# Regrouping the S5 stage's eight channel groups by row half when they are assigned to PSUM banks (kernel-tap and output matmuls)

A Trainium2 kernel in Tile, reviewed for correctness before it was run.

## The reference

~~~python
import math
import jax, jax.numpy as jnp
from jax import lax
import numpy as np
D_MODEL = 1024
BATCH = 1
SEQ = 1024
DEPTH = 1
BRANCH_WIDTH = D_MODEL // 2
N_BRANCH = 3
S5_WIDTH = BRANCH_WIDTH
S5_GROUP = 16
S5_GROUPS = S5_WIDTH // S5_GROUP
S5_STATE = 64
S5_DT_MIN = 0.001
S5_DT_MAX = 0.1
LRU_WIDTH = BRANCH_WIDTH
LRU_HEADS = 8
LRU_HEAD_DIM = LRU_WIDTH // LRU_HEADS
LRU_C = 8.0
LRU_A_MIN = 0.9
LRU_A_MAX = 0.999
CONV_WIDTH = 4
FOX_HEAD_DIM = 64
FOX_HEADS = BRANCH_WIDTH // FOX_HEAD_DIM
FOX_WIDTH = FOX_HEADS * FOX_HEAD_DIM
FOX_FORGET_BIAS = 3.0
Q_BLOCK = 128
FFN_HIDDEN = ((8 * D_MODEL + 3 * 256 - 1) // (3 * 256)) * 256
ALPHA = (2.0 * DEPTH) ** 0.25
BETA = (8.0 * DEPTH) ** -0.25
LN_EPS = 1e-5
IN_SIZES = (S5_WIDTH, LRU_WIDTH, LRU_WIDTH, FOX_WIDTH, FOX_WIDTH, FOX_WIDTH, FOX_HEADS, N_BRANCH * D_MODEL)
IN_TOTAL = sum(IN_SIZES)
kernel_name = "hybrid_s5_rglru_fox_deepnorm"
def _layer_norm(x, g, b):
    x32 = x.astype(jnp.float32)
    mu = jnp.mean(x32, axis=-1, keepdims=True)
    var = jnp.mean(jnp.square(x32 - mu), axis=-1, keepdims=True)
    y = (x32 - mu) * lax.rsqrt(var + LN_EPS) * g.astype(jnp.float32) + b.astype(jnp.float32)
    return y.astype(x.dtype)
def _linear_scan(a, b):
    def combine(left, right):
        a_l, b_l = left
        a_r, b_r = right
        return a_r * a_l, a_r * b_l + b_r
    _, h = lax.associative_scan(combine, (a, b), axis=1)
    return h
def _s5_branch(u, a_re, a_im, log_dt, b_re, b_im, c_re, c_im, d_skip, w_glu, b_glu):
    bsz, L, _ = u.shape
    f32 = jnp.float32
    ug = u.astype(f32).reshape(bsz, L, S5_GROUPS, S5_GROUP)
    lam = lax.complex(a_re.astype(f32), a_im.astype(f32))
    dt = jnp.exp(log_dt.astype(f32))[:, None]
    lam_bar = jnp.exp(lam * dt)
    b_c = lax.complex(b_re.astype(f32), b_im.astype(f32))
    b_bar = ((lam_bar - 1.0) / lam)[:, :, None] * b_c
    bu = jnp.einsum('blgc,gpc->blgp', ug.astype(jnp.complex64), b_bar)
    h = _linear_scan(jnp.broadcast_to(lam_bar, bu.shape), bu)
    c_c = lax.complex(c_re.astype(f32), c_im.astype(f32))
    y = jnp.einsum('blgp,gcp->blgc', h, c_c).real + d_skip.astype(f32).reshape(S5_GROUPS, S5_GROUP) * ug
    y = jax.nn.gelu(y.reshape(bsz, L, S5_WIDTH))
    y = y * jax.nn.sigmoid(y @ w_glu.astype(f32) + b_glu.astype(f32))
    return y.astype(u.dtype)
def _rglru_branch(xb, gate, conv_w, conv_b, w_a, b_a, w_x, b_x, lam):
    bsz, L, _ = xb.shape
    f32 = jnp.float32
    xp = jnp.pad(xb, ((0, 0), (CONV_WIDTH - 1, 0), (0, 0)))
    xc = conv_b + sum(conv_w[k] * xp[:, k:k + L] for k in range(CONV_WIDTH))
    xh = xc.reshape(bsz, L, LRU_HEADS, LRU_HEAD_DIM)
    r = jax.nn.sigmoid(jnp.einsum('blhi,hij->blhj', xh, w_a) + b_a).astype(f32)
    i = jax.nn.sigmoid(jnp.einsum('blhi,hij->blhj', xh, w_x) + b_x).astype(f32)
    log_a = -LRU_C * jax.nn.softplus(-lam.astype(f32).reshape(LRU_HEADS, LRU_HEAD_DIM)) * r
    a = jnp.exp(log_a)
    mult = jnp.sqrt(-jnp.expm1(2.0 * log_a))
    h = _linear_scan(a, mult * (i * xh.astype(f32)))
    y = jax.nn.gelu(gate.astype(f32)) * h.reshape(bsz, L, LRU_WIDTH)
    return y.astype(xb.dtype)
def _fox_branch(q, k, v, fg_logit, b_f):
    bsz, L, _ = q.shape
    f32 = jnp.float32
    q = q.reshape(bsz, L, FOX_HEADS, FOX_HEAD_DIM)
    k = k.reshape(bsz, L, FOX_HEADS, FOX_HEAD_DIM)
    v = v.reshape(bsz, L, FOX_HEADS, FOX_HEAD_DIM)
    log_f = jax.nn.log_sigmoid((fg_logit + b_f).astype(f32))
    cum = jnp.cumsum(log_f, axis=1).transpose(0, 2, 1)
    kpos = jnp.arange(L)
    scale = FOX_HEAD_DIM ** -0.5
    def one_block(blk):
        start = blk * Q_BLOCK
        qb = lax.dynamic_slice_in_dim(q, start, Q_BLOCK, axis=1)
        cq = lax.dynamic_slice_in_dim(cum, start, Q_BLOCK, axis=2)
        s = jnp.einsum('bqhd,bkhd->bhqk', qb, k).astype(f32) * scale
        s = s + cq[..., None] - cum[:, :, None, :]
        qpos = start + jnp.arange(Q_BLOCK)
        s = jnp.where(kpos[None, :] <= qpos[:, None], s, -jnp.inf)
        p = jax.nn.softmax(s, axis=-1)
        return jnp.einsum('bhqk,bkhd->bqhd', p.astype(v.dtype), v)
    out = lax.map(one_block, jnp.arange(L // Q_BLOCK))
    return out.transpose(1, 0, 2, 3, 4).reshape(bsz, L, FOX_WIDTH)
def setup_inputs(seed: int = 0) -> dict:
    key = jax.random.key(seed)
    ks = iter(jax.random.split(key, 40))
    f32 = jnp.float32
    def nrm(shape, scale):
        return scale * jax.random.normal(next(ks), shape, f32)
    n = jnp.arange(S5_STATE, dtype=f32)
    x = nrm((BATCH, SEQ, D_MODEL), 1.0)
    w_in = nrm((DEPTH, D_MODEL, IN_TOTAL), D_MODEL ** -0.5)
    b_f = FOX_FORGET_BIAS + nrm((DEPTH, FOX_HEADS), 0.1)
    b_gate = nrm((DEPTH, N_BRANCH * D_MODEL), 0.01)
    s5_a_re = -0.5 + nrm((DEPTH, S5_GROUPS, S5_STATE), 0.01)
    s5_a_im = math.pi * n + nrm((DEPTH, S5_GROUPS, S5_STATE), 0.01)
    s5_log_dt = jax.random.uniform(next(ks), (DEPTH, S5_GROUPS), f32, math.log(S5_DT_MIN), math.log(S5_DT_MAX))
    s5_b_re = nrm((DEPTH, S5_GROUPS, S5_STATE, S5_GROUP), (2 * S5_GROUP) ** -0.5)
    s5_b_im = nrm((DEPTH, S5_GROUPS, S5_STATE, S5_GROUP), (2 * S5_GROUP) ** -0.5)
    s5_c_re = nrm((DEPTH, S5_GROUPS, S5_GROUP, S5_STATE), (2 * S5_STATE) ** -0.5)
    s5_c_im = nrm((DEPTH, S5_GROUPS, S5_GROUP, S5_STATE), (2 * S5_STATE) ** -0.5)
    s5_d = nrm((DEPTH, S5_WIDTH), 1.0)
    s5_w_glu = nrm((DEPTH, S5_WIDTH, S5_WIDTH), S5_WIDTH ** -0.5)
    s5_b_glu = nrm((DEPTH, S5_WIDTH), 0.01)
    lru_conv_w = nrm((DEPTH, CONV_WIDTH, LRU_WIDTH), CONV_WIDTH ** -0.5)
    lru_conv_b = nrm((DEPTH, LRU_WIDTH), 0.01)
    lru_w_a = nrm((DEPTH, LRU_HEADS, LRU_HEAD_DIM, LRU_HEAD_DIM), LRU_HEAD_DIM ** -0.5)
    lru_b_a = nrm((DEPTH, LRU_HEADS, LRU_HEAD_DIM), 0.01)
    lru_w_x = nrm((DEPTH, LRU_HEADS, LRU_HEAD_DIM, LRU_HEAD_DIM), LRU_HEAD_DIM ** -0.5)
    lru_b_x = nrm((DEPTH, LRU_HEADS, LRU_HEAD_DIM), 0.01)
    a_c = jax.random.uniform(next(ks), (DEPTH, LRU_WIDTH), f32, LRU_A_MIN, LRU_A_MAX)
    sig = a_c ** (1.0 / LRU_C)
    lru_lambda = jnp.log(sig) - jnp.log1p(-sig)
    w_branch = nrm((DEPTH, N_BRANCH, BRANCH_WIDTH, D_MODEL), BRANCH_WIDTH ** -0.5)
    w_out = nrm((DEPTH, D_MODEL, D_MODEL), BETA * D_MODEL ** -0.5)
    ln1_g = 1.0 + nrm((DEPTH, D_MODEL), 0.01)
    ln1_b = nrm((DEPTH, D_MODEL), 0.01)
    w_ffn_gate = nrm((DEPTH, D_MODEL, FFN_HIDDEN), D_MODEL ** -0.5)
    w_ffn_up = nrm((DEPTH, D_MODEL, FFN_HIDDEN), D_MODEL ** -0.5)
    w_ffn_down = nrm((DEPTH, FFN_HIDDEN, D_MODEL), BETA * FFN_HIDDEN ** -0.5)
    ln2_g = 1.0 + nrm((DEPTH, D_MODEL), 0.01)
    ln2_b = nrm((DEPTH, D_MODEL), 0.01)
    return {"x": x, "w_in": w_in, "b_f": b_f, "b_gate": b_gate,
            "s5_a_re": s5_a_re, "s5_a_im": s5_a_im, "s5_log_dt": s5_log_dt,
            "s5_b_re": s5_b_re, "s5_b_im": s5_b_im, "s5_c_re": s5_c_re, "s5_c_im": s5_c_im,
            "s5_d": s5_d, "s5_w_glu": s5_w_glu, "s5_b_glu": s5_b_glu,
            "lru_conv_w": lru_conv_w, "lru_conv_b": lru_conv_b,
            "lru_w_a": lru_w_a, "lru_b_a": lru_b_a, "lru_w_x": lru_w_x, "lru_b_x": lru_b_x,
            "lru_lambda": lru_lambda, "w_branch": w_branch, "w_out": w_out,
            "ln1_g": ln1_g, "ln1_b": ln1_b,
            "w_ffn_gate": w_ffn_gate, "w_ffn_up": w_ffn_up, "w_ffn_down": w_ffn_down,
            "ln2_g": ln2_g, "ln2_b": ln2_b}
def reference(x, w_in, b_f, b_gate, s5_a_re, s5_a_im, s5_log_dt, s5_b_re, s5_b_im, s5_c_re, s5_c_im,
              s5_d, s5_w_glu, s5_b_glu, lru_conv_w, lru_conv_b, lru_w_a, lru_b_a, lru_w_x, lru_b_x,
              lru_lambda, w_branch, w_out, ln1_g, ln1_b, w_ffn_gate, w_ffn_up, w_ffn_down, ln2_g, ln2_b):
    split_at = np.cumsum(IN_SIZES)[:-1].tolist()
    bsz, L, _ = x.shape
    for l in range(DEPTH):
        z = x @ w_in[l]
        u_s5, x_lru, g_lru, q, k, v, fg, gate_logits = jnp.split(z, split_at, axis=-1)
        y_s5 = _s5_branch(u_s5, s5_a_re[l], s5_a_im[l], s5_log_dt[l], s5_b_re[l], s5_b_im[l],
                          s5_c_re[l], s5_c_im[l], s5_d[l], s5_w_glu[l], s5_b_glu[l])
        y_lru = _rglru_branch(x_lru, g_lru, lru_conv_w[l], lru_conv_b[l], lru_w_a[l], lru_b_a[l],
                              lru_w_x[l], lru_b_x[l], lru_lambda[l])
        y_fox = _fox_branch(q, k, v, fg, b_f[l])
        ys = jnp.stack([y_s5, y_lru, y_fox], axis=2)
        proj = jnp.einsum('blkc,kcd->blkd', ys, w_branch[l])
        gates = jax.nn.sigmoid(gate_logits + b_gate[l]).reshape(bsz, L, N_BRANCH, D_MODEL)
        mixed = jnp.sum(gates * proj, axis=2) @ w_out[l]
        x = _layer_norm(ALPHA * x + mixed, ln1_g[l], ln1_b[l])
        hid = jax.nn.silu(x @ w_ffn_gate[l]) * (x @ w_ffn_up[l])
        x = _layer_norm(ALPHA * x + hid @ w_ffn_down[l], ln2_g[l], ln2_b[l])
    return x
_first_inputs = setup_inputs
def setup_inputs(seed=0):
    import zlib
    import numpy as np
    out = dict(_first_inputs(seed))
    spreads = {}
    factors = {'b_f': 64.0,
     'b_gate': 64.0,
     's5_a_re': 64.0,
     's5_a_im': 64.0,
     's5_log_dt': 64.0,
     's5_b_re': 64.0,
     's5_b_im': 64.0,
     's5_c_re': 64.0,
     's5_c_im': 64.0,
     's5_b_glu': 64.0,
     'lru_conv_b': 6.043,
     'lru_b_a': 64.0,
     'lru_b_x': 64.0,
     'ln1_g': 24.099,
     'ln1_b': 23.692,
     'ln2_g': 29.994,
     'ln2_b': 32.058}
    for name, (base, spread) in spreads.items():
        noise = np.random.default_rng([zlib.crc32(name.encode()), seed]).standard_normal(out[name].shape)
        drawn = base * np.exp(spread * noise) if base else spread * noise
        out[name] = __import__('jax').numpy.asarray(drawn.astype(out[name].dtype))
    for name, factor in factors.items():
        out[name] = (out[name] * factor).astype(out[name].dtype)
    return out
_narrow_inputs = setup_inputs
def setup_inputs(seed=0):
    out = dict(_narrow_inputs(seed))
    wider = {'ln1_g': 4.63, 'ln1_b': 4.62, 'ln2_g': 6.17, 'ln2_b': 6.17}
    for name, times in wider.items():
        mean = out[name].mean()
        out[name] = (mean + times * (out[name] - mean)).astype(out[name].dtype)
    return out
_drawn_inputs = setup_inputs
def setup_inputs(seed=0):
    import zlib
    import numpy as np
    out = dict(_drawn_inputs(seed))
    spreads = {}
    factors = {}
    for name, (base, spread) in spreads.items():
        noise = np.random.default_rng([zlib.crc32(name.encode()), seed]).standard_normal(out[name].shape)
        drawn = base * np.exp(spread * noise) if base else spread * noise
        out[name] = __import__('jax').numpy.asarray(drawn.astype(out[name].dtype))
    for name, factor in factors.items():
        out[name] = (out[name] * factor).astype(out[name].dtype)
    return out
~~~

## The kernel before

This version failed with a data race:

~~~text
PsumBankConflict: PSUM bank conflict (core 0): PE WRITE(b1151_7128) and the earlier PE WRITE(b1151_7128) both use PSUM bank 3, partitions 0-31, and nothing orders them: the earlier instruction is PE instruction #4002 and engine PE is only synchronized with PE instructions through #3990. PSUM collision: two Tensor Engine matmuls from different row tiles (stationary operands at SBUF partitions 0 and 64, tiling mode 64x32) write the same PSUM bank quadrant (partitions 0-15 and 0-15) without ordering. The PE array runs different row tiles of one tiling mode concurrently; on trn2 this is NRT error 1004 (PSUM_COLLISION) at 4 or more fp32 columns per matmul and silently wrong sums at 1-2 columns. Order the two with a semaphore wait, or put them on different banks. (neuron-cc's scheduler fences such pairs, in a pass concourse does not run; Tile serializes the accesses to each PSUM bank.)
Prior Instruction I-7132 :  PE Matmult out=[dt.float32@b1151_7128_set+16:[[512, 16], [1, 112]]] in=[dt.float32@t1143_7095_set+512:[[1024, 64], [1, 112]], dt.float32@t1140_7072_set+320:[[512, 64], [1, 16]]] start_tensor_calc=False stop_tensor_calc=True tile_size=(64, 32) tile_position=(0, 0) 
Current Instruction I-7133 :  PE Matmult out=[dt.float32@b1151_7128_set+128:[[512, 16], [1, 16]]] in=[dt.float32@t1140_7072_set+32896:[[512, 64], [1, 16]], dt.float32@t1140_7072_set+33024:[[512, 64], [1, 16]]] start_tensor_calc=True stop_tensor_calc=False tile_size=(64, 32) tile_position=(64, 0) 
~~~

~~~python
import math
from contextlib import ExitStack
import numpy as np
import concourse.bass as bass
import concourse.tile as tile
from concourse import bacc, bass_utils, mybir
from concourse._compat import with_exitstack
from concourse.masks import make_identity
F32 = mybir.dt.float32
F32R = mybir.dt.float32r
I32 = mybir.dt.int32
AF = mybir.ActivationFunctionType
ALU = mybir.AluOpType
PSUM = bass.MemoryType.PSUM
DRAM = bass.MemoryType.DRAM
P = 128
S = 1024
D = 1024
NT = S // P
NK = D // P
BW = 512
NB = BW // P
HID = 2816
NH = HID // P
C_U, C_XL, C_GL, C_Q, C_K, C_V, C_F, C_G = 0, 512, 1024, 1536, 2048, 2560, 3072, 3080
HEADS = 8
GROUPS, STATES, GCH = 32, 64, 16
ALPHA = 2.0 ** 0.25
EPS = 1e-5
MAGIC = 12582912.0
MASKED = -1.0e30
NAMES = (
    "x", "w_in", "b_f", "b_gate", "s5_a_re", "s5_a_im", "s5_log_dt", "s5_b_re", "s5_b_im",
    "s5_c_re", "s5_c_im", "s5_d", "s5_w_glu", "s5_b_glu", "lru_conv_w", "lru_conv_b",
    "lru_w_a", "lru_b_a", "lru_w_x", "lru_b_x", "lru_lambda", "w_branch", "w_out",
    "ln1_g", "ln1_b", "w_ffn_gate", "w_ffn_up", "w_ffn_down", "ln2_g", "ln2_b",
)
@with_exitstack
def trunk(ctx: ExitStack, tc: tile.TileContext, A: dict, out: bass.AP, tap=None):
    nc = tc.nc
    PE, ACT, DVE, POOL, SP = nc.tensor, nc.scalar, nc.vector, nc.gpsimd, nc.sync
    const = ctx.enter_context(tc.tile_pool(name="const", bufs=1))
    sb = ctx.enter_context(tc.tile_pool(name="sb", bufs=1))
    psum = ctx.enter_context(tc.tile_pool(name="psum", bufs=1, space=PSUM))
    dram = ctx.enter_context(tc.tile_pool(name="dram", bufs=1, space=DRAM))
    early_stack = ExitStack()
    early = early_stack.enter_context(tc.tile_pool(name="early", bufs=1))
    SLOTS = {"x": 16, "y": 8, "t": 17, "ws": 2, "wh": 2, "wl": 2}
    count = [0]
    def new(tag, dt=F32, shape=(P, 1024)):
        count[0] += 1
        return sb.tile(list(shape), dt, name=f"{tag}{count[0]}", tag=tag, bufs=SLOTS[tag])
    def small(shape, dt=F32, name="c"):
        count[0] += 1
        return const.tile(list(shape), dt, name=f"{name}{count[0]}")
    def keep(shape, dt=F32, name="k"):
        count[0] += 1
        return early.tile(list(shape), dt, name=f"{name}{count[0]}")
    def scr_(shape, dt=F32):
        count[0] += 1
        return early.tile(list(shape), dt, name=f"sc{count[0]}", tag="sc", bufs=13)
    def bank(shape=(P, 512)):
        count[0] += 1
        return psum.tile(list(shape), F32, name=f"b{count[0]}", tag="b", bufs=6)
    def wide():
        count[0] += 1
        return psum.tile([P, 1024], F32, name=f"s{count[0]}", tag="s", bufs=1)
    def mm(o, a, b, first, last):
        PE.matmul(o, a, b, start=first, stop=last)
    def mm3(o, ah, al, bh, bl, first, last):
        mm(o, ah, bh, first, False)
        mm(o, ah, bl, False, False)
        mm(o, al, bh, False, last)
    def tt(e, o, a, b, op):
        return e.tensor_tensor(o, a, b, op)
    def ts(e, o, a, s1, op1, s2=None, op2=None):
        if op2 is None:
            return e.tensor_scalar(o, a, s1, None, op1)
        return e.tensor_scalar(o, a, s1, s2, op1, op2)
    def stt(o, a, s, b, op0, op1):
        return DVE.scalar_tensor_tensor(out=o, in0=a, scalar=s, in1=b, op0=op0, op1=op1)
    def split(src, hi, lo):
        ACT.copy(hi, src)
        tt(DVE, lo, src, hi.bitcast(F32), ALU.subtract)
    ident = small([P, P], name="ident")
    make_identity(nc, ident)
    ident_r = small([P, P], F32R, name="identr")
    DVE.tensor_copy(ident_r, ident)
    tri = scr_([P, P])
    POOL.memset(tri, 1.0)
    POOL.affine_select(tri, tri, pattern=[[1, P]], compare_op=ALU.is_ge, fill=0.0, base=0, channel_multiplier=-1)
    ones = scr_([P, P])
    POOL.memset(ones, 1.0)
    eps_t = small([P, 1], name="eps")
    POOL.memset(eps_t, EPS)
    XH = [[None] * 4 for _ in range(2)]
    XL = [[None] * 4 for _ in range(2)]
    def xh(h, k, c=slice(0, 512)):
        return XH[h][k // 2][:, k % 2, c]
    def xl(h, k, c=slice(0, 512)):
        return XL[h][k // 2][:, k % 2, c]
    def wcols(src, c0, n=P, kb=NK):
        st = new("ws", shape=(P, kb, n))
        SP.dma_start(st, src[:, c0 : c0 + n].rearrange("(k p) c -> p k c", p=P))
        hi, lo = new("wh", F32R, (P, kb, n)), new("wl", F32R, (P, kb, n))
        split(st, hi, lo)
        return hi, lo
    x_in = A["x"]
    for h in range(2):
        parts = []
        for j in range(4):
            tb = 4 * h + j
            xt = new("t")
            SP.dma_start(xt, x_in[tb * P : (tb + 1) * P, :])
            hi, lo = new("t", F32R), new("t", F32R)
            split(xt, hi, lo)
            parts.append((hi, lo))
        for kp in range(4):
            XH[h][kp] = new("x", F32R, (P, 2, 512))
            XL[h][kp] = new("x", F32R, (P, 2, 512))
            for kk in range(2):
                k = 2 * kp + kk
                pa, pb = bank(), bank()
                for j in range(4):
                    mm(pa[:, j * P : (j + 1) * P], parts[j][0][:, k * P : (k + 1) * P], ident_r, True, True)
                    mm(pb[:, j * P : (j + 1) * P], parts[j][1][:, k * P : (k + 1) * P], ident_r, True, True)
                ACT.copy(XH[h][kp][:, kk, :], pa)
                DVE.tensor_copy(XL[h][kp][:, kk, :], pb)
    w_in = A["w_in"]
    def zblock(c0, sink):
        hi, lo = wcols(w_in, c0)
        for h in range(2):
            ps = bank()
            for k in range(NK):
                mm3(ps, hi[:, k, :], lo[:, k, :], xh(h, k), xl(h, k), k == 0, k == NK - 1)
            sink(h, ps)
    rows = keep([92, P], name="rows")
    def put_rows(r, ap):
        SP.dma_start(rows[r : r + ap.shape[0], :], ap)
    put_rows(0, A["b_gate"].rearrange("(n p) -> n p", p=P))
    put_rows(24, A["lru_conv_w"].rearrange("k (n p) -> (k n) p", p=P))
    put_rows(40, A["lru_conv_b"].rearrange("(n p) -> n p", p=P))
    put_rows(44, A["lru_b_a"].rearrange("(n a) d -> n (a d)", a=2))
    put_rows(48, A["lru_b_x"].rearrange("(n a) d -> n (a d)", a=2))
    put_rows(52, A["lru_lambda"].rearrange("(n p) -> n p", p=P))
    put_rows(56, A["s5_b_glu"].rearrange("(n p) -> n p", p=P))
    put_rows(60, A["s5_a_re"].rearrange("(n a) d -> n (a d)", a=2))
    put_rows(76, A["s5_a_im"].rearrange("(n a) d -> n (a d)", a=2))
    pr = bank()
    PE.transpose(pr[:, 0:92], rows, ident[0:92, 0:92])
    cols = small([P, 92], name="cols")
    DVE.tensor_copy(cols, pr[:, 0:92])
    half = small([P, 60], name="half")
    ts(DVE, half, cols[:, 0:60], 0.5, ALU.mult)
    bf_b = keep([P, HEADS], name="bf")
    SP.dma_start(bf_b, A["b_f"].rearrange("(a h) -> a h", a=1).broadcast_to([P, HEADS]))
    def pexp(x, shape):
        f = lambda dt=F32: scr_(shape, dt)
        xc, kf, r, q, s, ki = f(), f(), f(), f(), f(), f(I32)
        ts(DVE, xc, x, -87.0, ALU.max, 88.5, ALU.min)
        ts(DVE, kf, xc, 1.4426950408889634, ALU.mult, MAGIC, ALU.add)
        ts(DVE, kf, kf, MAGIC, ALU.subtract)
        stt(r, kf, -0.693359375, xc, ALU.mult, ALU.add)
        stt(r, kf, 2.12194440e-4, r, ALU.mult, ALU.add)
        ts(DVE, q, r, 1.0 / 5040, ALU.mult)
        for n in (720, 120, 24, 6, 2, 1):
            stt(q, q, 1.0 / n, r, ALU.add, ALU.mult)
        ts(DVE, kf, kf, 127.0, ALU.add, 8388608.0, ALU.mult)
        DVE.tensor_copy(ki, kf)
        ts(DVE, s, x, -87.0, ALU.is_ge)
        tt(DVE, s, s, ki.bitcast(F32), ALU.mult)
        return q, s
    def log1p_unit(e, shape):
        f = lambda: scr_(shape)
        w, w2, p = f(), f(), f()
        ts(DVE, w, e, 2.0, ALU.add)
        DVE.reciprocal(w, w)
        tt(DVE, w, w, e, ALU.mult)
        tt(DVE, w2, w, w, ALU.mult)
        ts(DVE, p, w2, 2.0 / 17, ALU.mult)
        for n in (15, 13, 11, 9, 7, 5, 3):
            stt(p, p, 2.0 / n, w2, ALU.add, ALU.mult)
        stt(p, p, 2.0, w, ALU.add, ALU.mult)
        return p
    def softplus_neg(t, shape):
        na = scr_(shape)
        stt(na, t, -1.0, t, ALU.mult, ALU.min)
        q, s = pexp(na, shape)
        e = scr_(shape)
        stt(e, q, 1.0, s, ALU.add, ALU.mult)
        p = log1p_unit(e, shape)
        ts(DVE, na, t, 0.0, ALU.min)
        tt(DVE, p, p, na, ALU.subtract)
        return p
    fh, fl = keep([P, NK, HEADS], F32R, "fh"), keep([P, NK, HEADS], F32R, "fl")
    fst = keep([P, NK, HEADS], name="fst")
    SP.dma_start(fst, w_in[:, C_F : C_F + HEADS].rearrange("(k p) c -> p k c", p=P))
    split(fst, fh, fl)
    pf = bank()
    for tb in range(NT):
        h, c = tb // 4, slice((tb % 4) * P, (tb % 4 + 1) * P)
        for k in range(NK):
            mm3(pf[:, tb * HEADS : (tb + 1) * HEADS], xh(h, k, c), xl(h, k, c), fh[:, k, :], fl[:, k, :], k == 0, k == NK - 1)
    NF = NT * HEADS
    tf = scr_([P, NT, HEADS])
    tt(DVE, tf, pf[:, 0:NF].rearrange("p (t h) -> p t h", h=HEADS), bf_b.unsqueeze(1).broadcast_to([P, NT, HEADS]), ALU.add)
    spf = softplus_neg(tf.rearrange("p t h -> p (t h)"), [P, NF])
    before = scr_([P, NF])
    DVE.memset(before[:, 0:HEADS], 0.0)
    for tb in range(1, NT):
        a, b = (tb - 1) * HEADS, tb * HEADS
        tt(DVE, before[:, b : b + HEADS], before[:, a:b], spf[:, a:b], ALU.add)
    pcum = bank()
    mm(pcum[:, 0:NF], tri, spf, True, False)
    mm(pcum[:, 0:NF], ones, before, False, True)
    ck = keep([P, NF], name="ck")
    DVE.tensor_copy(ck, pcum[:, 0:NF])
    cq = keep([P, NF], name="cq")
    ts(DVE, cq, pcum[:, 0:NF], -1.0, ALU.mult)
    pct = bank()
    PE.transpose(pct[0:NF, 0:P], ck, ident)
    ckt = keep([NF, P], name="ckt")
    DVE.tensor_copy(ckt, pct[0:NF, 0:P])
    ck_d = dram.tile([NT, HEADS, P], F32, name="ck_d")
    SP.dma_start(ck_d.rearrange("t h p -> (t h) p"), ckt)
    if tap: tap("cum", cq)
    def attention(p, a, qk, k2, v, yt):
        hd = 2 * p + a
        qs, k1 = qk
        own = slice(64 * a, 64 * a + 64)
        nck = new("t")
        SP.dma_start(nck.rearrange("p (t c) -> p t c", t=NT), ck_d[:, hd, :].unsqueeze(0).broadcast_to([P, NT, P]))
        for i in range(NT):
            n = (i + 1) * P
            blk = slice(i * P, n)
            col = slice(i * HEADS + hd, i * HEADS + hd + 1)
            pt = new("t")
            ts(POOL, pt[:, 0:n], nck[:, 0:n], cq[:, col], ALU.add)
            POOL.affine_select(pt[:, blk], pt[:, blk], pattern=[[-1, P]], compare_op=ALU.is_ge, fill=MASKED, base=0, channel_multiplier=1)
            ps = wide()
            for c0 in range(0, n, 512):
                c = slice(c0, min(c0 + 512, n))
                mm(ps[:, c], qs[:, blk], k1[:, c], True, False)
                mm(ps[:, c], qs[own, blk], k2[own, c], False, True)
            m, nm, l, rl = [sb.tile([P, 1], F32, name=f"st{count[0]}_{e}", tag=f"st{e}", bufs=4) for e in range(4)]
            count[0] += 1
            DVE.tensor_tensor_reduce(out=pt[:, 0:n], in0=ps[:, 0:n], in1=pt[:, 0:n], scale=1.0, scalar=-3.0e38, op0=ALU.add, op1=ALU.max, accum_out=m)
            ts(DVE, nm, m, -1.0, ALU.mult)
            ACT.activation(pt[:, 0:n], pt[:, 0:n], AF.Exp, bias=nm, accum_out=l)
            DVE.reciprocal(rl, l)
            ph, pl = new("t", F32R), new("t", F32R)
            ACT.activation(ph[:, 0:n], pt[:, 0:n], AF.Copy, scale=rl)
            stt(pl[:, 0:n], pt[:, 0:n], rl, ph[:, 0:n].bitcast(F32), ALU.mult, ALU.subtract)
            po = bank()
            for k0 in range(0, i + 1, 4):
                ks = list(range(k0, min(k0 + 4, i + 1)))
                w = len(ks) * P
                ta, tb_ = bank(), bank()
                for j, k in enumerate(ks):
                    mm(ta[:, j * P : (j + 1) * P], ph[:, k * P : (k + 1) * P], ident_r, True, True)
                    mm(tb_[:, j * P : (j + 1) * P], pl[:, k * P : (k + 1) * P], ident_r, True, True)
                tr = new("t", F32R, (P, 2, 512))
                ACT.copy(tr[:, 0, 0:w], ta[:, 0:w])
                DVE.tensor_copy(tr[:, 1, 0:w], tb_[:, 0:w])
                for j, k in enumerate(ks):
                    for e in range(2):
                        mm(po[:, 0:P], v[k // 4][:, k % 4, a, :], tr[:, e, j * P : (j + 1) * P], k == 0 and e == 0, k == i and e == 1)
            half_o = sb.tile([64, P], F32, name=f"ho{count[0]}", tag="ho", bufs=2)
            ACT.copy(half_o, po[64:P, 0:P])
            tt(DVE, yt[own, blk], po[0:64, 0:P], half_o, ALU.add)
    YH, YL = [None] * NB, [None] * NB
    for p in range(HEADS // 2):
        qa, qb, ka, kb_, k2 = [new("t", F32R) for _ in range(5)]
        A_, B_ = slice(0, 64), slice(64, P)
        def q_sink(h, ps, qa=qa, qb=qb):
            c = slice(512 * h, 512 * h + 512)
            ACT.mul(qa[A_, c], ps[A_, :], 0.125)
            ACT.mul(qb[B_, c], ps[B_, :], 0.125)
            stt(qa[B_, c], ps[A_, :], 0.125, qa[A_, c].bitcast(F32), ALU.mult, ALU.subtract)
            stt(qb[A_, c], ps[B_, :], 0.125, qb[B_, c].bitcast(F32), ALU.mult, ALU.subtract)
        def k_sink(h, ps, ka=ka, kb_=kb_, k2=k2):
            c = slice(512 * h, 512 * h + 512)
            ACT.copy(ka[A_, c], ps[A_, :])
            ACT.copy(kb_[B_, c], ps[B_, :])
            DVE.tensor_copy(ka[B_, c], ps[A_, :])
            DVE.tensor_copy(kb_[A_, c], ps[B_, :])
            tt(DVE, k2[A_, c], ps[A_, :], ka[A_, c].bitcast(F32), ALU.subtract)
            tt(DVE, k2[B_, c], ps[B_, :], kb_[B_, c].bitcast(F32), ALU.subtract)
        zblock(C_Q + p * P, q_sink)
        zblock(C_K + p * P, k_sink)
        vh, vl = wcols(w_in, C_V + p * P)
        v = []
        for h in range(2):
            vt = new("t", F32R, (P, 4, 2, P))
            ps = bank()
            for j in range(4):
                c = slice(j * P, (j + 1) * P)
                for k in range(NK):
                    mm3(ps[:, c], xh(h, k, c), xl(h, k, c), vh[:, k, :], vl[:, k, :], k == 0, k == NK - 1)
            pv = ps.rearrange("p (t a d) -> p t a d", t=4, a=2)
            ACT.copy(vt[:, :, :, 0:64], pv)
            tt(DVE, vt[:, :, :, 64:P], pv, vt[:, :, :, 0:64].bitcast(F32), ALU.subtract)
            v.append(vt)
        yt = new("t")
        attention(p, 0, (qa, ka), k2, v, yt)
        attention(p, 1, (qb, kb_), k2, v, yt)
        YH[p], YL[p] = new("y", F32R), new("y", F32R)
        split(yt, YH[p], YL[p])
        if tap: tap(f"yfox{p}", yt)
    u_d = dram.tile([NB, P, 8, P], F32, name="u_d")
    xl_d = dram.tile([NB, P, S], F32, name="xl_d")
    gl_d = dram.tile([NB, P, S], F32, name="gl_d")
    def plain_sink(dst):
        def sink(h, ps):
            st = sb.tile([P, 512], F32, name=f"zs{count[0]}", tag="zs", bufs=2)
            count[0] += 1
            ACT.copy(st, ps)
            SP.dma_start(dst[:, 512 * h : 512 * h + 512], st)
        return sink
    def u_sink(b):
        def sink(h, ps):
            st = sb.tile([P, 512], F32, name=f"zs{count[0]}", tag="zs", bufs=2)
            count[0] += 1
            ACT.copy(st.rearrange("p (j c) -> p c j", j=8), ps.rearrange("p (c j) -> p c j", j=8))
            SP.dma_start(u_d[b][:, :, 64 * h : 64 * h + 64], st.rearrange("p (j c) -> p j c", j=8))
        return sink
    for b in range(NB):
        zblock(C_XL + b * P, plain_sink(xl_d[b]))
        zblock(C_GL + b * P, plain_sink(gl_d[b]))
    for b in range(NB):
        zblock(C_U + b * P, u_sink(b))
    mixed = [None] * NK
    MH = [[None] * 4 for _ in range(2)]
    ML = [[None] * 4 for _ in range(2)]
    def gate_block(b, d):
        g = new("t")
        def sink(h, ps):
            r = b * 8 + d
            ACT.activation(g[:, 512 * h : 512 * h + 512], ps, AF.Tanh, bias=half[:, r : r + 1], scale=0.5)
        zblock(C_G + b * D + d * P, sink)
        return g
    def merge(b, yh, yl, order, gates=None):
        wb = None
        for d in range(NK):
            g = gates[d] if gates else gate_block(b, d)
            if d % 2 == 0:
                wb = wcols(A["w_branch"][b], d * P, 2 * P, NB)
            c = slice((d % 2) * P, (d % 2 + 1) * P)
            if order == 0:
                mixed[d] = new("t")
            for h in range(2):
                hs = slice(512 * h, 512 * h + 512)
                ps = bank()
                for k in range(NB):
                    mm3(ps, wb[0][:, k, c], wb[1][:, k, c], yh[k][:, hs], yl[k][:, hs], k == 0, k == NB - 1)
                if order == 0:
                    stt(mixed[d][:, hs], g[:, hs], 1.0, ps, ALU.add, ALU.mult)
                else:
                    stt(g[:, hs], g[:, hs], 1.0, ps, ALU.add, ALU.mult)
                    tt(POOL, mixed[d][:, hs], mixed[d][:, hs], g[:, hs], ALU.add)
                if order == 2:
                    if d % 2 == 0:
                        MH[h][d // 2] = new("x", F32R, (P, 2, 512))
                        ML[h][d // 2] = new("x", F32R, (P, 2, 512))
                    mh, ml = MH[h][d // 2][:, d % 2, :], ML[h][d // 2][:, d % 2, :]
                    ACT.mul(mh, mixed[d][:, hs], 0.5)
                    stt(ml, mixed[d][:, hs], 0.5, mh.bitcast(F32), ALU.mult, ALU.subtract)
            if order == 2 and tap: tap(f"mixed{d}", mixed[d])
    def reload(src, scale):
        yh, yl = [], []
        for b in range(NB):
            st = new("ws")
            SP.dma_start(st, src[b])
            hi, lo = new("y", F32R), new("y", F32R)
            if scale == 1.0:
                split(st, hi, lo)
            else:
                ACT.mul(hi, st, scale)
                stt(lo, st, scale, hi.bitcast(F32), ALU.mult, ALU.subtract)
            yh.append(hi)
            yl.append(lo)
        return yh, yl
    merge(2, YH, YL, 0)
    sp_l = softplus_neg(cols[:, 52:56], [P, NB])
    c4 = keep([P, NB], name="c4")
    ts(DVE, c4, sp_l, 2.0, ALU.mult)
    bd = []
    bdt = new("t", shape=(P, 2, NB, P))
    POOL.memset(bdt, 0.0)
    for n in ("lru_w_a", "lru_w_x"):
        t = bdt[:, len(bd)]
        v4 = A[n].rearrange("(n a) i j -> a i n j", a=2)
        for a in range(2):
            SP.dma_start(t[64 * a : 64 * a + 64, :, 64 * a : 64 * a + 64], v4[a])
        bd.append(t)
    ylru_d = dram.tile([NB, P, S], F32, name="ylru_d")
    for b in range(NB):
        xlt, glt = new("t"), new("t")
        SP.dma_start(xlt, xl_d[b])
        SP.dma_start(glt, gl_d[b])
        xc = new("t")
        w = lambda k: cols[:, 24 + 4 * k + b : 25 + 4 * k + b]
        ts(DVE, xc, xlt, w(3), ALU.mult, cols[:, 40 + b : 41 + b], ALU.add)
        for k in range(3):
            sh = 3 - k
            stt(xc[:, sh:], xlt[:, : S - sh], w(k), xc[:, sh:], ALU.mult, ALU.add)
        ta, tx = new("t"), new("t")
        for i, (dst, r) in enumerate(((ta, 44 + b), (tx, 48 + b))):
            for h in range(2):
                hs = slice(512 * h, 512 * h + 512)
                ps = bank()
                mm(ps, bd[i][:, b, :], xc[:, hs], True, True)
                ACT.activation(dst[:, hs], ps, AF.Tanh, bias=half[:, r : r + 1], scale=0.5)
        ACT.activation(ta, ta, AF.Tanh, bias=c4[:, b : b + 1], scale=c4[:, b : b + 1])
        stt(tx, tx, 1.0, xc, ALU.add, ALU.mult)
        dd = new("t")
        ts(DVE, dd, ta, 1.0, ALU.add)
        DVE.reciprocal(dd, dd)
        ACT.activation(ta, ta, AF.Sqrt)
        tt(DVE, tx, tx, ta, ALU.mult)
        tt(DVE, tx, tx, dd, ALU.mult)
        ts(DVE, dd, dd, 2.0, ALU.mult, -1.0, ALU.add)
        DVE.tensor_tensor_scan(xc, data0=dd, data1=tx, initial=0.0, op0=ALU.mult, op1=ALU.add)
        ACT.activation(glt, glt, AF.Gelu_apprx_tanh)
        tt(DVE, xc, xc, glt, ALU.mult)
        SP.dma_start(ylru_d[b], xc)
        if tap: tap(f"ylru{b}", xc)
    NG2 = GROUPS // 2
    ldt = scr_([P, GROUPS])
    SP.dma_start(ldt, A["s5_log_dt"].rearrange("(a g) -> a g", a=1).broadcast_to([P, GROUPS]))
    q_, s_ = pexp(ldt, [P, GROUPS])
    dta = scr_([P, GROUPS])
    stt(dta, q_, 1.0, s_, ALU.add, ALU.mult)
    dt = keep([P, NG2], name="dt")
    dv = dta.rearrange("p (b a) -> p a b", a=2)
    for a in range(2):
        DVE.tensor_copy(dt[64 * a : 64 * a + 64, :], dv[64 * a : 64 * a + 64, a, :])
    are, aim = cols[:, 60:76], cols[:, 76:92]
    ex = scr_([P, 2, NG2])
    tt(DVE, ex[:, 0, :], are, dt, ALU.mult)
    ts(DVE, ex[:, 1, :], ex[:, 0, :], 8.0, ALU.mult)
    q_, s_ = pexp(ex.rearrange("p a b -> p (a b)"), [P, 2 * NG2])
    eab = keep([P, 2, NG2], name="eab")
    stt(eab.rearrange("p a b -> p (a b)"), q_, 1.0, s_, ALU.add, ALU.mult)
    em1 = scr_([P, NG2])
    tt(DVE, em1, q_[:, 0:NG2], s_[:, 0:NG2], ALU.mult)
    ts(DVE, s_, s_, 1.0, ALU.subtract)
    tt(DVE, em1, em1, s_[:, 0:NG2], ALU.add)
    NA = 8
    ang = scr_([P, NA, NG2])
    tt(DVE, ang[:, 0, :], aim, dt, ALU.mult)
    for i in range(1, NA):
        ts(DVE, ang[:, i, :], ang[:, 0, :], 8.0 * 2 ** (i - 1), ALU.mult)
    tn = scr_([P, NA, NG2])
    ts(DVE, tn, ang, 1.0 / (2 * math.pi), ALU.mult, MAGIC, ALU.add)
    ts(DVE, tn, tn, MAGIC, ALU.subtract)
    c1 = 6.28125
    c2 = float(np.float32(np.round((2 * math.pi - c1) * 2.0**21) / 2.0**21))
    c3 = 2 * math.pi - c1 - c2
    stt(ang, tn, -c1, ang, ALU.mult, ALU.add)
    stt(ang, tn, -c2, ang, ALU.mult, ALU.add)
    stt(ang, tn, -c3, ang, ALU.mult, ALU.add)
    ts(DVE, ang, ang, 0.5, ALU.mult, 1.6, ALU.min)
    ts(DVE, ang, ang, -1.6, ALU.max)
    sn, cs_ = scr_([P, NA, NG2]), scr_([P, NA, NG2])
    c2h, s2 = [keep([P, NA, NG2], name="tr") for _ in range(2)]
    ACT.activation(sn, ang, AF.Sin)
    stt(cs_, ang, -1.0, ang, ALU.mult, ALU.min)
    ts(DVE, cs_, cs_, math.pi / 2, ALU.add)
    ACT.activation(cs_, cs_, AF.Sin)
    stt(s2, sn, 2.0, cs_, ALU.mult, ALU.mult)
    cm1 = scr_([P, NA, NG2])
    stt(cm1, sn, -2.0, sn, ALU.mult, ALU.mult)
    ts(DVE, c2h, cm1, 1.0, ALU.add)
    pw = [keep([P, 9, NG2], name="pwr"), keep([P, 9, NG2], name="pwi")]
    tt(DVE, pw[1][:, 1, :], eab[:, 0, :], s2[:, 0, :], ALU.mult)
    tt(DVE, pw[0][:, 1, :], eab[:, 0, :], c2h[:, 0, :], ALU.mult)
    lr = scr_([P, NG2])
    tt(DVE, lr, em1, c2h[:, 0, :], ALU.mult)
    tt(DVE, lr, lr, cm1[:, 0, :], ALU.add)
    inv, tmp = scr_([P, NG2]), scr_([P, NG2])
    tt(DVE, inv, are, are, ALU.mult)
    tt(DVE, tmp, aim, aim, ALU.mult)
    tt(DVE, inv, inv, tmp, ALU.add)
    DVE.reciprocal(inv, inv)
    bt = [keep([P, NG2], name="btr"), keep([P, NG2], name="bti")]
    tt(DVE, bt[0], lr, are, ALU.mult)
    tt(DVE, tmp, pw[1][:, 1, :], aim, ALU.mult)
    tt(DVE, bt[0], bt[0], tmp, ALU.add)
    tt(DVE, bt[0], bt[0], inv, ALU.mult)
    tt(DVE, bt[1], pw[1][:, 1, :], are, ALU.mult)
    tt(DVE, tmp, lr, aim, ALU.mult)
    tt(DVE, bt[1], bt[1], tmp, ALU.subtract)
    tt(DVE, bt[1], bt[1], inv, ALU.mult)
    def cmul(e, o, a, b, scratch, neg=False):
        tt(e, o[0], a[0], b[0], ALU.mult)
        tt(e, scratch, a[1], b[1], ALU.mult)
        tt(e, o[0], o[0], scratch, ALU.add if neg else ALU.subtract)
        tt(e, o[1], a[1], b[0], ALU.mult)
        tt(e, scratch, a[0], b[1], ALU.mult)
        tt(e, o[1], o[1], scratch, ALU.subtract if neg else ALU.add)
    scp = keep([P, 4, NG2], name="scp")
    for n in (1, 2, 4):
        cmul(DVE, [w[:, n + 1 : 2 * n + 1, :] for w in pw], [w[:, 1 : n + 1, :] for w in pw],
             [w[:, n : n + 1, :].broadcast_to([P, n, NG2]) for w in pw], scp[:, 0:n, :])
    dg = keep([GCH, GROUPS], name="dg")
    SP.dma_start(dg, A["s5_d"].rearrange("(g c) -> c g", c=GCH))
    u5 = u_d.rearrange("b (g c) j t -> b j c g t", c=GCH)
    z_d = dram.tile([NB, GCH, 8, 240], F32, name="z_d")
    g_d = dram.tile([NB, P, 8, P], F32, name="g_d")
    g5 = g_d.rearrange("b (g c) j t -> b j c g t", c=GCH)
    ys5_d = dram.tile([NB, P, S], F32, name="ys5_d")
    b_v = [A["s5_b_re"], A["s5_b_im"]]
    c_v = [A["s5_c_re"], A["s5_c_im"]]
    last_pool = None
    for qd in range(NB):
        bl4 = slice(4 * qd, 4 * qd + 4)
        prm = new("t", shape=(P, 8, 4, GCH))
        braw = [prm[:, 0], prm[:, 1]]
        craw = [prm[:, 2], prm[:, 3]]
        bb = [prm[:, 4], prm[:, 5]]
        scr = prm[:, 6]
        for i in range(2):
            for a in range(2):
                src = b_v[i].rearrange("(b a) p c -> a p b c", a=2)[a][:, bl4, :]
                SP.dma_start(braw[i][64 * a : 64 * a + 64], src)
        for i in range(2):
            nat = sb.tile([P, STATES], F32, name=f"nat{qd}{i}", tag="nat", bufs=1)
            SP.dma_start(nat, c_v[i].rearrange("g c p -> (g c) p")[qd * P : (qd + 1) * P, :])
            pc = bank()
            PE.transpose(pc[0:64, 0:P], nat, ident)
            pv = pc[0:64, 0:P].rearrange("p (b a c) -> p a b c", a=2, c=GCH)
            for a in range(2):
                ts(DVE, craw[i][64 * a : 64 * a + 64], pv[:, a], 1.0 if i == 0 else -1.0, ALU.mult)
        bc = lambda t: t[:, bl4].unsqueeze(2).broadcast_to([P, 4, GCH])
        cmul(POOL, bb, braw, [bc(bt[0]), bc(bt[1])], scr)
        def powers(base, k0, n, neg):
            o = new("t", shape=(P, 2, 4, 8, GCH))
            dst = [o[:, i, :, 8 - n if n < 8 else 0 :, :] for i in range(2)]
            e4 = lambda t: t.unsqueeze(2).broadcast_to([P, 4, n, GCH])
            pk = [w[:, k0 : k0 + n, bl4].rearrange("p k b -> p b k").unsqueeze(3).broadcast_to([P, 4, n, GCH]) for w in pw]
            sc = new("t", shape=(P, 4, 8, GCH))
            cmul(POOL, dst, [e4(base[0]), e4(base[1])], pk, sc[:, :, 0:n, :], neg)
            return o
        cl = powers(craw, 1, 8, True)
        bbp = powers(bb, 1, 7, False)
        for i in range(2):
            POOL.tensor_copy(bbp[:, i, :, 0, :], bb[i])
        bl = new("t", shape=(P, 2, 4, P))
        for i in range(2):
            pb = bank()
            for k in range(4):
                PE.transpose(pb[:, k * P : (k + 1) * P], bbp[:, i, k].rearrange("p m c -> p (m c)"), ident)
            ACT.copy(bl[:, i].rearrange("p b s -> p (b s)"), pb)
        for hf in range(2):
            zs = new("t", shape=(GCH, 4, 240))
            POOL.memset(zs[:, :, 0:112], 0.0)
            pk_ = bank([GCH, 4, P])
            for gg in range(4):
                g = 4 * hf + gg
                k, rw = g // 2, slice(64 * (g % 2), 64 * (g % 2) + 64)
                for i in range(2):
                    mm(pk_[:, gg, 0:GCH], bb[i][rw, k, :], craw[i][rw, k, :], i == 0, i == 1)
                for i in range(2):
                    mm(pk_[:, gg, GCH:P], bb[i][rw, k, :], cl[rw, i, k, 0:7, :].rearrange("p m c -> p (m c)"), i == 0, i == 1)
            DVE.tensor_copy(zs[:, :, 112:240], pk_)
            dd4 = sb.tile([GCH, 4, GCH], F32, name=f"dd{qd}{hf}", tag="dd", bufs=2)
            gs = slice(8 * qd + 4 * hf, 8 * qd + 4 * hf + 4)
            tt(DVE, dd4, ident[0:GCH, 0:GCH].unsqueeze(1).broadcast_to([GCH, 4, GCH]), dg[:, gs].unsqueeze(2).broadcast_to([GCH, 4, GCH]), ALU.mult)
            tt(DVE, zs[:, :, 112:128], zs[:, :, 112:128], dd4, ALU.add)
            SP.dma_start(z_d[qd][:, 4 * hf : 4 * hf + 4, :], zs)
        wt, ut = new("t", shape=(P, 8, P)), new("t", shape=(P, 8, P))
        for m in range(8):
            r = slice(m * GCH, (m + 1) * GCH)
            SP.dma_start(wt[r], z_d[qd][:, :, m * GCH : m * GCH + P])
            SP.dma_start(ut[r], u5[qd][7 - m])
        cs = new("t", shape=(P, 2, 4, P))
        POOL.memset(cs[:, 0, :, 0:1], 1.0)
        POOL.memset(cs[:, 1, :, 0:1], 0.0)
        scr2 = new("t", shape=(P, 4, 64))
        for i in range(7):
            n = 1 << i
            e = [t[:, 1 + i, bl4].unsqueeze(2).broadcast_to([P, 4, n]) for t in (c2h, s2)]
            cmul(POOL, [cs[:, j, :, n : 2 * n] for j in range(2)], [cs[:, j, :, 0:n] for j in range(2)], e, scr2[:, :, 0:n])
        r8 = new("t", shape=(P, 2, 4, P))
        POOL.tensor_copy(r8[:, 0], eab[:, 1, bl4].unsqueeze(2).broadcast_to([P, 4, P]))
        POOL.memset(r8[:, 0, :, 0:1], 0.0)
        scr3 = r8[:, 1]
        sp_ = [bank([P, 4, P]), bank([P, 4, P])]
        for g in range(8):
            k, rw = g // 2, slice(64 * (g % 2), 64 * (g % 2) + 64)
            for i in range(2):
                mm(sp_[i][rw, k, :], bl[:, i, k, rw], ut[:, g, :], True, True)
        gg_ = new("t", shape=(P, 2, 4, P))
        tt(DVE, gg_[:, 0], cs[:, 0], sp_[0], ALU.mult)
        tt(DVE, scr3, cs[:, 1], sp_[1], ALU.mult)
        tt(DVE, gg_[:, 0], gg_[:, 0], scr3, ALU.add)
        tt(DVE, gg_[:, 1], cs[:, 0], sp_[1], ALU.mult)
        tt(DVE, scr3, cs[:, 1], sp_[0], ALU.mult)
        tt(DVE, gg_[:, 1], gg_[:, 1], scr3, ALU.subtract)
        fl2 = lambda t: t.rearrange("p b c -> p (b c)")
        for i in range(2):
            DVE.tensor_tensor_scan(fl2(gg_[:, i]), data0=fl2(r8[:, 0]), data1=fl2(gg_[:, i]), initial=0.0, op0=ALU.mult, op1=ALU.add)
        hh = new("t", shape=(P, 2, 4, P))
        POOL.memset(hh[:, :, :, 0:1], 0.0)
        cut = lambda t: t[:, :, 0 : P - 1]
        cmul(DVE, [hh[:, 0, :, 1:], hh[:, 1, :, 1:]], [cut(gg_[:, 0]), cut(gg_[:, 1])], [cut(cs[:, 0]), cut(cs[:, 1])], cut(scr3))
        yg = new("t", shape=(P, 8, P))
        for hf in range(2):
            py = bank([P, 4, P])
            for gg in range(4):
                g = 4 * hf + gg
                k, rw = g // 2, slice(64 * (g % 2), 64 * (g % 2) + 64)
                mm(py[:, gg, :], wt[:, g, :], ut[:, g, :], True, False)
                for i in range(2):
                    mm(py[:, gg, :], cl[rw, i, k].rearrange("p m c -> p (m c)"), hh[rw, i, k, :], False, i == 1)
            ACT.activation(yg[:, 4 * hf : 4 * hf + 4, :], py, AF.Gelu_apprx_tanh)
        for j in range(8):
            SP.dma_start(g5[qd][j], yg[j * GCH : (j + 1) * GCH])
    yq = []
    for b in range(NB):
        t = new("t")
        SP.dma_start(t, g_d[b].rearrange("c j t -> c (j t)"))
        yq.append(t)
        if tap: tap(f"yq{b}", t)
    for b in range(NB):
        wg = new("ws", shape=(P, NB, P))
        SP.dma_start(wg, A["s5_w_glu"][:, b * P : (b + 1) * P].rearrange("(k p) c -> p k c", p=P))
        sg, yo = new("t"), new("t")
        for h in range(2):
            hs = slice(512 * h, 512 * h + 512)
            ps = bank()
            for k in range(NB):
                mm(ps, wg[:, k, :], yq[k][:, hs], k == 0, k == NB - 1)
            ACT.activation(sg[:, hs], ps, AF.Tanh, bias=half[:, 56 + b : 57 + b], scale=0.5)
            stt(yo.rearrange("p (c j) -> p j c", j=8)[:, 4 * h : 4 * h + 4, :], sg[:, hs].rearrange("p (j c) -> p j c", j=4), 1.0,
                yq[b][:, hs].rearrange("p (j c) -> p j c", j=4), ALU.add, ALU.mult)
        SP.dma_start(ys5_d[b], yo)
        if tap: tap(f"ys5{b}", yo)
    yh, yl = reload(ylru_d, 1.0)
    merge(1, yh, yl, 1)
    yh, yl = reload(ys5_d, 0.5)
    gates = [gate_block(0, d) for d in range(NK)]
    merge(0, yh, yl, 2, gates)
    early_stack.close()
    late = ctx.enter_context(tc.tile_pool(name="late", bufs=1))
    def bcast_row(ap):
        st = new("ws")
        SP.dma_start(st, ap.rearrange("(a d) -> a d", a=1).broadcast_to([P, D]))
        count[0] += 1
        t = late.tile([P, D], F32, name=f"ln{count[0]}", tag="ln", bufs=2)
        POOL.tensor_copy(t, st)
        return t
    def norm(r, g, b):
        st = sb.tile([P, 2, 6], F32, name=f"bn{count[0]}", tag="bn", bufs=2)
        mv = sb.tile([P, 2], F32, name=f"mv{count[0]}", tag="mv", bufs=2)
        rs = sb.tile([P, 1], F32, name=f"rs{count[0]}", tag="rs", bufs=2)
        count[0] += 1
        for i in range(2):
            DVE.bn_stats(st[:, i, :], r[:, 512 * i : 512 * i + 512])
        DVE.bn_aggr(mv, st)
        ACT.activation(rs, mv[:, 1:2], AF.Sqrt, bias=eps_t)
        DVE.reciprocal(rs, rs)
        ts(DVE, r, r, mv[:, 0:1], ALU.subtract, rs, ALU.mult)
        tt(DVE, r, r, g, ALU.mult)
        tt(DVE, r, r, b, ALU.add)
    woh, wol = [], []
    for k in range(NK):
        st = new("ws")
        SP.dma_start(st, A["w_out"][k * P : (k + 1) * P, :])
        hi, lo = new("t", F32R), new("t", F32R)
        split(st, hi, lo)
        woh.append(hi)
        wol.append(lo)
    g1, b1 = bcast_row(A["ln1_g"]), bcast_row(A["ln1_b"])
    acc = [None] * NT
    for h in range(2):
        for kp in range(4):
            XH[h][kp] = XL[h][kp] = None
        for j in range(4):
            tb = 4 * h + j
            c = slice(j * P, (j + 1) * P)
            xr = new("ws")
            SP.dma_start(xr, x_in[tb * P : (tb + 1) * P, :])
            acc[tb] = new("y")
            for dh in range(2):
                ds_ = slice(512 * dh, 512 * dh + 512)
                ps = bank()
                for k in range(NK):
                    mm3(ps, MH[h][k // 2][:, k % 2, c], ML[h][k // 2][:, k % 2, c], woh[k][:, ds_], wol[k][:, ds_], k == 0, k == NK - 1)
                stt(acc[tb][:, ds_], xr[:, ds_], ALPHA, ps, ALU.mult, ALU.add)
            norm(acc[tb], g1, b1)
            if tap: tap(f"x1_{tb}", acc[tb])
            for kq in range(2):
                if j == 0:
                    for kp in (2 * kq, 2 * kq + 1):
                        XH[h][kp] = new("x", F32R, (P, 2, 512))
                        XL[h][kp] = new("x", F32R, (P, 2, 512))
                hl = new("t", F32R, (P, 2, 512))
                split(acc[tb][:, 512 * kq : 512 * kq + 512], hl[:, 0], hl[:, 1])
                pa = wide().rearrange("p (i k c) -> p i k c", i=2, k=4)
                for i in range(2):
                    for kk in range(4):
                        mm(pa[:, i, kk, :], hl[:, i, kk * P : (kk + 1) * P], ident_r, True, True)
                for kk in range(2):
                    ACT.copy(XH[h][2 * kq + kk][:, :, c], pa[:, 0, 2 * kk : 2 * kk + 2])
                    DVE.tensor_copy(XL[h][2 * kq + kk][:, :, c], pa[:, 1, 2 * kk : 2 * kk + 2])
    g2 = b2 = None
    CH = 3
    chunks = [list(range(c, min(c + CH, NH))) for c in range(0, NH, CH)]
    for ci, chunk in enumerate(chunks):
        hid, wd = [], []
        for hb in chunk:
            wg_h, wg_l = wcols(A["w_ffn_gate"], hb * P)
            wu_h, wu_l = wcols(A["w_ffn_up"], hb * P)
            hh_, hl_ = new("t", F32R), new("t", F32R)
            for h in range(2):
                hs = slice(512 * h, 512 * h + 512)
                pg, pu = bank(), bank()
                for k in range(NK):
                    mm3(pg, wg_h[:, k, :], wg_l[:, k, :], xh(h, k), xl(h, k), k == 0, k == NK - 1)
                for k in range(NK):
                    mm3(pu, wu_h[:, k, :], wu_l[:, k, :], xh(h, k), xl(h, k), k == 0, k == NK - 1)
                sg = sb.tile([P, 512], F32, name=f"sg{count[0]}", tag="zs", bufs=2)
                count[0] += 1
                ACT.activation(sg, pg, AF.Silu)
                tt(DVE, sg, sg, pu, ALU.mult)
                split(sg, hh_[:, hs], hl_[:, hs])
            hid.append((hh_, hl_))
            st = new("ws")
            SP.dma_start(st, A["w_ffn_down"][hb * P : (hb + 1) * P, :])
            wd_h, wd_l = new("t", F32R), new("t", F32R)
            split(st, wd_h, wd_l)
            wd.append((wd_h, wd_l))
        if ci == len(chunks) - 1:
            g2, b2 = bcast_row(A["ln2_g"]), bcast_row(A["ln2_b"])
        for tb in range(NT):
            c = slice(tb * P, (tb + 1) * P)
            for dh in range(2):
                ds_ = slice(512 * dh, 512 * dh + 512)
                ps = bank()
                for n, ((ah, al), (bh, bl_)) in enumerate(zip(hid, wd)):
                    mm3(ps, ah[:, c], al[:, c], bh[:, ds_], bl_[:, ds_], n == 0, n == len(chunk) - 1)
                if ci == 0:
                    stt(acc[tb][:, ds_], acc[tb][:, ds_], ALPHA, ps, ALU.mult, ALU.add)
                else:
                    tt(DVE, acc[tb][:, ds_], acc[tb][:, ds_], ps, ALU.add)
            if ci == len(chunks) - 1:
                norm(acc[tb], g2, b2)
                SP.dma_start(out[tb * P : (tb + 1) * P, :], acc[tb])
def kernel(**inputs):
    nc = bacc.Bacc("TRN2", target_bir_lowering=False, num_devices=1)
    arrays, aps = {}, {}
    for n in NAMES:
        a = np.asarray(inputs[n])
        a = np.ascontiguousarray(a.reshape(a.shape[1:]))
        arrays[n] = a
        aps[n] = nc.dram_tensor(n, a.shape, F32, kind="ExternalInput").ap()
    out = nc.dram_tensor("out_dram", (S, D), F32, kind="ExternalOutput").ap()
    with tile.TileContext(nc) as tc:
        trunk(tc, aps, out)
    r = bass_utils.run_bass_kernel_spmd(nc, [arrays], core_ids=[0])
    return r.results[0]["out_dram"].reshape(1, S, D)
~~~

## The change

Within each quad of eight S5 groups, the loops over `hf` now take the groups of one parity, so every 64-row matmul that lands in one PSUM bank reads its operands from the same half of the SBUF partitions. Bank `hf` of `pk_` and of `py` holds groups `2*gg + hf`, with `rw` fixed at `64*hf`. The consumers follow the new order through step-2 slices: the skip weights `dg[:, gs]`, the store into `z_d`, and the gelu output into `yg`. The aim is to remove the unordered pair of row tiles in one bank without adding waits or changing the arithmetic.

~~~diff
--- before.py
+++ after.py
@@ -556,20 +556,19 @@
             zs = new("t", shape=(GCH, 4, 240))
             POOL.memset(zs[:, :, 0:112], 0.0)
             pk_ = bank([GCH, 4, P])
             for gg in range(4):
-                g = 4 * hf + gg
-                k, rw = g // 2, slice(64 * (g % 2), 64 * (g % 2) + 64)
+                k, rw = gg, slice(64 * hf, 64 * hf + 64)
                 for i in range(2):
                     mm(pk_[:, gg, 0:GCH], bb[i][rw, k, :], craw[i][rw, k, :], i == 0, i == 1)
                 for i in range(2):
                     mm(pk_[:, gg, GCH:P], bb[i][rw, k, :], cl[rw, i, k, 0:7, :].rearrange("p m c -> p (m c)"), i == 0, i == 1)
             DVE.tensor_copy(zs[:, :, 112:240], pk_)
             dd4 = sb.tile([GCH, 4, GCH], F32, name=f"dd{qd}{hf}", tag="dd", bufs=2)
-            gs = slice(8 * qd + 4 * hf, 8 * qd + 4 * hf + 4)
+            gs = slice(8 * qd + hf, 8 * qd + 8, 2)
             tt(DVE, dd4, ident[0:GCH, 0:GCH].unsqueeze(1).broadcast_to([GCH, 4, GCH]), dg[:, gs].unsqueeze(2).broadcast_to([GCH, 4, GCH]), ALU.mult)
             tt(DVE, zs[:, :, 112:128], zs[:, :, 112:128], dd4, ALU.add)
-            SP.dma_start(z_d[qd][:, 4 * hf : 4 * hf + 4, :], zs)
+            SP.dma_start(z_d[qd][:, hf:8:2, :], zs)
         wt, ut = new("t", shape=(P, 8, P)), new("t", shape=(P, 8, P))
         for m in range(8):
             r = slice(m * GCH, (m + 1) * GCH)
             SP.dma_start(wt[r], z_d[qd][:, :, m * GCH : m * GCH + P])
@@ -608,14 +607,13 @@
         yg = new("t", shape=(P, 8, P))
         for hf in range(2):
             py = bank([P, 4, P])
             for gg in range(4):
-                g = 4 * hf + gg
-                k, rw = g // 2, slice(64 * (g % 2), 64 * (g % 2) + 64)
-                mm(py[:, gg, :], wt[:, g, :], ut[:, g, :], True, False)
+                k, rw = gg, slice(64 * hf, 64 * hf + 64)
+                mm(py[:, gg, :], wt[:, 2 * k + hf, :], ut[:, 2 * k + hf, :], True, False)
                 for i in range(2):
                     mm(py[:, gg, :], cl[rw, i, k].rearrange("p m c -> p (m c)"), hh[rw, i, k, :], False, i == 1)
-            ACT.activation(yg[:, 4 * hf : 4 * hf + 4, :], py, AF.Gelu_apprx_tanh)
+            ACT.activation(yg[:, hf:8:2, :], py, AF.Gelu_apprx_tanh)
         for j in range(8):
             SP.dma_start(g5[qd][j], yg[j * GCH : (j + 1) * GCH])
     yq = []
     for b in range(NB):
~~~

## The check

The check is the build for the chip, then a run in the instruction-level simulator with its race detector on. The run must end, and the outputs must be finite and agree with the reference within bounds. The ways it can end:

A. it passes
B. a data race: two accesses to the same memory (SBUF, PSUM or DRAM) that nothing orders, a PSUM bank conflict among them
C. a semaphore race: a wait that different increments can meet, or an increment or clear that is not ordered with a wait and can change what the wait sees
D. deadlock or hang: instructions wait on each other for ever, whether the build finds the cycle, the simulator stops, or the run times out
E. NaN or inf turns up in an output or on the way
F. wrong values: finite, but they differ from the reference by more than the check allows
G. a read of memory that was never written or still holds another tile's data, or an access out of bounds
H. the build refuses the kernel: no space, an operand or instruction that the hardware rules do not allow, or a check of the builder such as low-precision accumulation
I. the chip stops the program with an error

## The review, before the run

**Row tiles per bank (the reported fault).**
- `pk_`: each bank receives 16 matmuls, all with `rw = slice(64 * hf, 64 * hf + 64)`. Every one is a 64x32 tile at row 0 (`hf=0`) or row 64 (`hf=1`). The two halves use separate `bank()` tiles.
- `py`: each `gg` issues one K=128 matmul and two K=64 matmuls, the latter always at row `64*hf`. The report concerns row tiles of one tiling mode. Here the K=128 and K=64 modes alternate, and the K=64 row never changes inside a bank.
- Attention already puts a K=128 matmul and then a K=64 matmul into one bank, at row 0 and at row 64. By a count of matmuls in program order, the earlier instruction #4002 is the last one of the first `gg` of the first `pk_`, so attention had run without complaint. The reverse step, K=64 to K=128 in one bank, is new in `py`; nothing in the report suggests it is treated differently.
- `sp_[i][rw, k, :]`: K=128, outputs at partitions 0–63 or 64–127. These are column tiles of one row tile, so they are safe.
- Every matmul after S5 (GLU, merge, `w_out`, FFN, transposes) has K=128.

**Bank reuse.** Tag `b` has 6 slots and each quad uses ten banks. Each bank is read by DVE or ACT before release, and the next first write waits on that reader. A row-0 user and a later row-64 user are therefore ordered.

**Accumulation bits.** The Trainium skill's page "PSUM — Partial Sum Buffer" says a starting matmul clears bits over the bank in the written quadrants. In `pk_` columns 0:16 finish before columns 16:128 start, and in `py` each `gg` finishes before the next. No open group loses its partial sum.

**Index consistency.**
- Group `g = 2*gg + hf` gives `k = g//2 = gg` and parity `hf`, matching `bb[i][rw, k]`, `cl[rw, i, k]` and `hh[rw, i, k]`.
- `gs = slice(8*qd + hf, 8*qd + 8, 2)` yields four groups for either `hf`: 0,2,4,6 or 1,3,5,7. The largest index is 31, inside `dg`.
- `z_d[qd][:, hf:8:2, :]` is [16,4,240], the same as `zs`. Both halves together cover all eight groups before `wt` reads them.
- `wt[:, 2*k + hf, :]` and `ut[:, 2*k + hf, :]` name group g. `yg[:, hf:8:2, :]` restores natural order for `g5`.

**S5 algebra past the old stopping point.**
- Row block m of `wt` starts at column 16m and of `ut` holds input position 7−m, so output j sees lag j−7+m; negative lags hit the zeroed 112 columns.
- `bbp` slot m carries power m and `cl` slot j carries power j+1. The rotated scan, reset by `r8[..., 0:1] = 0`, and the shift into `hh[..., 1:]` agree.

**Numerics.** `s5_log_dt` times 64 lies between about −442 and −147, so dt underflows to 0 in the reference, and `pexp` gives 0 through `is_ge -87`. Then `bt` is 0 and `eab` is 1, and before the GLU the branch reduces to gelu(D·u). Nothing divides by zero, because `are` stays near −32. The large matmuls use three-term splits.

**Uninitialised reads.** `zs`, `wt`, `ut`, `cs`, `hh`, `yg` and `yo` are fully written; `scr3` is written before it is read.

**Slots.** No tile is added, removed or reordered, and the previous version was built. The tight spot is `XH` taking tag `x` while `MH`/`ML` hold all 16. It resolves because the matmuls of j=1..3 do not depend on `XH`.

**Least trust.** The unexecuted second half (the last two merges, norms, FFN with `AF.Silu`) deserves least trust, because the earlier run stopped before it. Next come the step-2 slices with an odd start (1:8:2), which need a rounded-up count of 4.

A 0.77, B 0.06, C 0.01, D 0.02, E 0.02, F 0.06, G 0.02, H 0.03, I 0.01

Forecast: A

## The result

The version passed the check.

## Why

**The conflict reported before.** The offsets place it. The earlier matmul writes the bank from column 16 and reads `bb[1]` with `cl` at `i=1`, `k=0`, row 0: the last matmul of `gg=0`, `hf=0`. The later one writes from column 128 and reads `bb[0]` and `craw[0]` with `k=0` at partition 64: the first of `gg=1`.

A count in program order agrees on #4002.
- 3396 PE instructions come before `merge(2, ...)`: 128 for x, 1 for rows, 192 for `pf`, 3 for the cumulative sum, 2496 for attention with its projections, 576 for the other z blocks.
- The merge adds 576 and the LRU 16, which gives 3988.
- The first quad then adds 2 and 8 transposes and 4 matmuls, which gives 4002.

The error says PE is synchronized only through #3990, so no wait stood between neighbours in that bank.

**Why it holds now.** The change adds no wait; it removes the pair. With `k, rw = gg, slice(64 * hf, 64 * hf + 64)` all 16 matmuls into one `pk_` bank use one row tile. Row 0 and row 64 go to two `bank()` tiles. When a slot comes round again, its DVE or ACT reader stands between the old writers and the new one.

In `py` each `gg` issues one K=128 matmul, then two K=64 matmuls at the same `64*hf`. The report concerns row tiles "of one tiling mode", and only one K=64 row tile remains per bank. The passing run shows that the detector accepts this mixture, including the step from K=64 back to K=128. Whether `py` in its old order would have been reported is not run.

**Accumulation.** `py` starts a new group at each `gg` only after the last one has closed (`False, i == 1`). Columns 0:16 of `pk_` close before 16:128 start. Per the Trainium skill's PSUM page, a start clears bits over the whole bank in the written quadrants, so interleaving these groups would have lost partial sums.

**Group order.** Bank `hf` now holds groups `2*gg + hf`. Four other places had to follow: `gs = slice(8 * qd + hf, 8 * qd + 8, 2)`, the store to `z_d[qd][:, hf:8:2, :]`, `2 * k + hf` on `wt` and `ut`, and `yg[:, hf:8:2, :]`. A contiguous slice left in any one of the three slices keeps its shape and builds a permutation. For example, the old `gs` would add the skip weights of groups 0–3 to groups 0, 2, 4, 6: finite wrong values (not run).

**What the values do not settle.** `s5_log_dt` times 64 is at most about −147, so dt is 0. `bt` is then 0 (taking Sin of 0 as 0), and with it `bb`, `bl`, the scan and `hh`. Every product in `pk_` is zero, as are the two K=64 products in `py`. The comparison therefore tests the skip path through `dg`, `z_d`, `wt`, `ut` and `yg`. It does not test `k` and `rw` in the state products; those rest on reading `g = 2*gg + hf`, `k = g//2`.

**Everything later.** The earlier run stopped in the first quad. The rest of S5, two merges, the norms and the FFN are shown only by the passing run, and no margin to the bounds is given.

## On a chip

The Trainium skill's PSUM page records collisions between different row tiles of one tiling mode; it does not say what a K=128 matmul and a K=64 matmul back to back in one bank do on silicon, so `py` and the attention scores rest there on the simulator's rule. The pass also does not show that the chip's activation results for Exp, Tanh, Sqrt, Sin, Gelu and Silu stay within the bounds. No chip run is shown.

## The review in hindsight

The forecast was right. The step that decided it was checking `rw` over all matmuls of one bank, then finding the reader that separates row-0 and row-64 users of a reused slot. The count to #4002 agrees with the offsets in the error text, and it correctly marks how far the earlier run got.

The review also followed the new group order through every consumer, where a silent permutation could have entered.

One real gap: it found that dt underflows and the branch "reduces to gelu(D·u)", but drew nothing from it about what the value check can see. The same fact means `bb` and `hh` are zero, so the value check cannot see a wrong `k` or `rw` in the state products. Its 0.06 for wrong values therefore applied mainly to the skip path and the later stages. On the step from K=64 to K=128 in `py`, it said only that nothing suggested different treatment; the pass has since settled that for the simulator.

## What to carry to other kernels

When small-K matmuls share a PSUM bank and quadrant, list the start partition of every stationary operand there: two row tiles of one tiling mode need a wait or an explicit drain between them, or separate banks, and regrouping the loop can give the last without a wait. After such a regrouping, follow the new order through every slice that still carries the old one, because a contiguous slice of equal length builds and permutes data silently. Before trusting a value check, work out whether the inputs make the changed products zero.
